# A change to a kernel

A Trainium2 kernel in raw Bass. Each change is traced through the code before it is run; then its result is given, and at the end why.

## The inputs

From the reference program:

~~~python
D_MODEL = 1024
BATCH = 1
SEQ = 256
DEPTH = 1
N_META = 16
CHUNK = 128
PAD = CHUNK - N_META
CONF_WIDTH = D_MODEL
CONF_KERNEL = 31
SSM_INNER = 2 * D_MODEL
SSM_HEAD_DIM = 64
SSM_HEADS = SSM_INNER // SSM_HEAD_DIM
SSM_GROUPS = 4
SSM_STATE = 128
SSM_CONV = 7
XBC_WIDTH = SSM_INNER + 2 * SSM_GROUPS * SSM_STATE
N_BRANCHES = 2
N_EXPERTS = 16
CAPACITY_FACTOR = 2
EXPERT_FF = 2 * D_MODEL
OFF_CONF = 0
OFF_Z = OFF_CONF + 2 * CONF_WIDTH
OFF_XBC = OFF_Z + SSM_INNER
OFF_DT = OFF_XBC + XBC_WIDTH
OFF_GATE = OFF_DT + 2 * SSM_HEADS
IN_WIDTH = OFF_GATE + N_BRANCHES * D_MODEL
EPS = 1e-6
GLA_HEADS = 4
GLA_DK = 64
GLA_DV = 128
GLA_GATE_RANK = 16
GLA_GATE_TEMP = 16.0
GLA_CHUNK = 64
SWA_HEADS = 8
SWA_KV_HEADS = 2
SWA_HEAD_DIM = 64
SWA_WINDOW = 128
SWA_BLOCK = 128
PEER_HEADS = 8
PEER_N_KEYS = 128
PEER_N_EXPERTS = PEER_N_KEYS * PEER_N_KEYS
PEER_QUERY_DIM = 256
PEER_TOPK = 16
PEER_TOKEN_BLOCK = 128
RMS_EPS = 1e-6
GLA_QK_WIDTH = GLA_HEADS * GLA_DK
def setup_inputs(seed=0):
    out = dict(first_inputs(seed))
    for name, value in second_inputs(seed + 1).items():
        if name != "x":
            out[name + "_2"] = value
    return out
def setup_inputs(seed=0):
    import zlib
    import numpy as np
    out = dict(_drawn_inputs(seed))
    spreads = {}
    factors = {'b_conf_dw': 3.736,
     'conf_ln_g': 6.147,
     'conf_ln_b': 6.094,
     'b_ssm_conv': 3.054,
     'ssm_d': 6.537,
     'w_ssm_norm': 4.605,
     'w_norm_ffn': 3.852,
     'norm1_g_2': 7.273,
     'norm2_g_2': 64.0,
     'b_gla_alpha_2': 8.0,
     'gla_norm_g_2': 24.645,
     'swa_sinks_2': 40.28,
     'swa_norm_g_2': 64.0,
     'final_g_2': 8.111}
    for name, (base, spread) in spreads.items():
        noise = np.random.default_rng([zlib.crc32(name.encode()), seed]).standard_normal(out[name].shape)
        drawn = base * np.exp(spread * noise) if base else spread * noise
        out[name] = __import__('jax').numpy.asarray(drawn.astype(out[name].dtype))
    for name, factor in factors.items():
        out[name] = (out[name] * factor).astype(out[name].dtype)
    return out
~~~

## The kernel

This version passes the check below. Parts that the changes do not touch are left out, as marked.

~~~python
from contextlib import ExitStack
import concourse.bass as bass
from concourse import mybir
P = 128
F32 = mybir.dt.float32
F32R = mybir.dt.float32r
U32 = mybir.dt.uint32
ACT = mybir.ActivationFunctionType
ALU = mybir.AluOpType
AX_X = mybir.AxisListType.X
D = 1024
KT = D // P
SEQ = 256
META = 16
T = META + SEQ
TT = ((0, 128), (128, 128), (256, T - 256))
EPS = 1e-6
CONF_TAPS = 31
CONF_PAD = CONF_TAPS // 2
# ... lines 20 to 24 left out
GROUPS = 4
# ... lines 26 to 32 left out
EXPERTS = 16
CAP = 2 * T // EXPERTS
FF = 2 * D
FT = FF // P
FIRST = 1
RING = 4
SLOT = 4096
# ... lines 40 to 50 left out
        self.sem, self.n = sem, 0
# ... lines 52 to 55 left out
    def link(self, eng, ins):
        self.step(ins)
        eng.wait_ge(self.sem, self.n)
# ... lines 59 to 64 left out
        self.freed = {}
# ... lines 66 to 75 left out
    def load(self, sp, i):
        if i >= RING:
            sp.wait_ge(*self.freed[i - RING])
        self.fetch(sp, i)
# ... lines 80 to 94 left out
    neg, exp, w_out, log_out = (s.sem(f"{name}_{k}") for k in ("neg", "exp", "w", "log"))
# ... lines 96 to 120 left out
SCANS = (FWD, BWD)
SCAN_COLS = [sum(n for _, n, _ in scan) for scan in SCANS]
DECAYS = 3
SCAN_ALL = sum(SCAN_COLS)
# ... lines 125 to 127 left out
ADA_AT = 288
# ... lines 129 to 164 left out
def mixer(nc, s):
    w, ps = s.t1, s.ps
    tiles, ada = plan_mixer(s)
    pos = {(kind, m): t for t, (kind, m, _, _) in enumerate(tiles)}
# ... lines 169 to 191 left out
        w.freed[unit] = (ada_done, k + 1)
# ... lines 193 to 213 left out
    with nc.Block() as block:
        @block.gpsimd
        def _(pool):
# ... lines 217 to 225 left out
            pool.affine_select(out=s.since[:, :, :], in_=s.since[:, :, :], compare_op=ALU.is_ge, fill=0.0,
                               base=0, pattern=[[P, len(TT)], [-1, T]], channel_multiplier=1).then_inc(masks, 1)
# ... lines 228 to 235 left out
        def _(sp):
# ... lines 237 to 240 left out
            before = {tiles[pos["ssm", m]][2]: m + 1 for m in range(1, 3)}
            for i in range(len(w.units)):
                w.load(sp, i)
                if i == ada[-1] + RING:
                    sp.wait_ge(ada_out, 1 + HALVES - 8)
                    for q in range(4):
                        sp.dma_start(s.mod48[q // 2:48:2, 64 * (q % 2):64 * (q % 2) + 64], s.modrow[32 * q:32 * q + 1, :, :])\
# ... lines 248 to 268 stand in the diff
            def convolve(padded, out, ms, taps, bias, n_taps, done):
                for j in range(n_taps):
                    for m in ms:
                        tap = taps[:, m * n_taps + j:m * n_taps + j + 1]
                        src = padded[:, m, j:j + T]
                        if j == 0:
                            ins = dve.tensor_scalar(out[:, m, :], src, tap, bias[:, m:m + 1], ALU.mult, ALU.add)
                        else:
                            dve.wait_ge(s.dve.sem, s.dve.n - (len(ms) - 1))
# ... lines 278 to 283 left out
                    if j == n_taps - 2:
                        dve.wait_ge(s.dve.sem, s.dve.n)
# ... lines 286 to 290 left out
            def conv_conf():
                for half in range(2):
# ... lines 293 to 296 left out
                    part = s.cpad[:, 4 * half:4 * half + 4, CONF_PAD:CONF_PAD + T]
# ... lines 298 to 459 left out
            for m in range(KT):
# ... lines 461 to 467 left out
                dve.tensor_tensor(s.u[:, m, :], s.u[:, m, :], s.gates[:, KT + m, :], ALU.add).then_inc(evac_d, 1)
# ... lines 469 to 482 left out
            link(dve.tensor_tensor(s.mod[:, :], ps[:, 3, 0:48], s.col("ada_b"), ALU.add))
            for m in range(KT):
                t = pos["out", m]
                dve.wait_ge(tiled, t + 1)
                dve.tensor_tensor(s.h[:, m, :], s.h[:, m, :], ps[:, t % 2, 0:T], ALU.add).then_inc(evac_d, 1)
                if m + 2 < KT:
                    lower_weights(parts_of[pos["out", m + 2]][0])
# ... lines 490 to 496 stand in the diff
                if t >= 2:
                    pe.wait_ge(*evac[t - 2])
                bank = ps[:, t % 2, :]
                if kind == "dt":
                    for j, (t0, n) in enumerate(TT):
                        for k in range(KT):
                            last = pe.matmul(bank[0:n, j * 64:j * 64 + 64], s.u[:, k, t0:t0 + n], wt[:, k, :],
                                             start=k == 0, stop=k == KT - 1)
                elif kind in ("sum", "var"):
                    pe.wait_ge(*((conf_done, KT) if kind == "sum" else (centred2, 1)))
                    src = s.conf if kind == "sum" else lngrid
                    for k in range(KT):
                        last = pe.matmul(bank[:, 0:T], s.ones[:, :], src[:, k, :], start=k == 0, stop=k == KT - 1)
                elif t not in parts_of:
                    for k in range(KT):
                        last = pe.matmul(bank[:, 0:T], wt[:, k, c:c + P], s.u[:, k, :], start=k == 0, stop=k == KT - 1)
                else:
                    hi, hi_sem, lo, lo_sem = {"conf": (s.conf_hi, c_hi, s.conf_lo, c_lo), "ssm": (s.y_hi, y_hi, s.y_lo, y_lo),
                                              "out": (s.m_hi, m_hi, s.u_lo, m_lo)}.get(kind, (s.u_hi_mid, u_hi, s.u_lo_mid, u_lo))
                    if t == mid[0]:
                        pe.wait_ge(u_lo, 1)
                    for n in parts_of[t]:
                        k0 = parts[n][1]
                        pe.wait_ge(w_hi, n + 1)
                        for src, sem in ((hi, hi_sem), (lo, lo_sem)):
                            for k in range(KT):
                                if m == 0 and t not in mid:
                                    pe.wait_ge(sem, k0 + k + 1)
# ... lines 525 to 530 stand in the diff
                                             start=False, stop=n == parts_of[t][-1] and k == KT - 1)
                last.then_inc(tiled, 1)
            def ada_products(k):
                wt = w.wait(pe, ada[k])
                at = 64 * k if k < 8 else ADA_AT
# ... lines 536 to 538 left out
                if k >= 8:
                    pe.wait_ge(y_out, k - 7)
# ... lines 541 to 554 left out
            def turn_sums():
                pe.wait_ge(sums, 1)
                for j, (t0, n) in enumerate(TT):
                    last = pe.matmul(ps[0:n, 3, 64 * j:64 * j + 64], s.csT[:, t0:t0 + n], s.ident[0:64, 0:64],
                                     is_transpose=True, start=True, stop=True)
# ... lines 560 to 567 left out
            def turn_x(i):
                j, q = i // 4, i % 4
                t0, n = TT[j]
# ... lines 571 to 574 left out
                for r in range(4):
                    last = pe.matmul(ps[0:n, 5 + i % 3, P * r:P * r + P], s.xbc[:, 4 * q + r, t0:t0 + n], s.ident[:, :],
                                     is_transpose=True, start=True, stop=True)
                last.then_inc(xt, 1)
            def rows(h):
# ... lines 580 to 585 left out
            def scan_pair(p):
# ... lines 587 to 589 left out
                for d in range(2):
                    for j, (t0, n) in enumerate(TT):
                        c0, width, at = SCANS[d][j]
# ... lines 593 to 598 left out
            def sum_squares(ms):
                for m in ms:
                    pe.wait_ge(squared, m + 1)
                    pe.matmul(ps[:, 7, 0:T], s.ones[:, :], s.sq[:, m % 4, :], start=m == 0, stop=m == IT - 1,
                              skip_group_check=True).then_inc(y_sum, 1)
# ... lines 604 to 655 left out
            for m in range(KT):
                proj(pos["ssm", m])
                if m == 3:
                    pe.wait_ge(ada_sent, 16 * 4)
# ... lines 660 to 680 stand in the diff
            def round_weights(n):
                act.wait_ge(*w.ready[parts[n][0]])
# ... lines 683 to 685 left out
                act.activation(upper_part(n), weights_of(n), ACT.Copy).then_inc(w_hi, 1)
# ... lines 687 to 718 left out
            def decays(h):
# ... lines 720 to 722 left out
                for d in range(2):
                    for j, (t0, n) in enumerate(TT):
                        c0, width, at = SCANS[d][j]
# ... lines 726 to 822 left out
            act.activation(s.std[:, :], ps[:, 7, 0:T], ACT.Sqrt, bias=s.eps[:, 0:1], scale=1.0 / INNER).then_inc(ystd, 1)
# ... lines 824 to 827 left out
            for m in range(KT):
                for n in parts_of[pos["ssm", m]]:
                    round_weights(n + 2)
                act.wait_ge(evac_d, KT + m + 1)
                act.activation(s.m_hi[:, m, :], s.u[:, m, :], ACT.Copy).then_inc(m_hi, 1)
            for m in range(KT):
                if m + 2 < KT:
                    round_weights(parts_of[pos["out", m + 2]][0])
                act.wait_ge(evac_d, 2 * KT + m + 1)
                act.activation(s.conf[:, m, :], s.h[:, m, :], ACT.Square).then_inc(hsq, 1)
SLOTS = EXPERTS * CAP
HALF = 64
PAIR = HALF + CAP
# ... lines 841 to 855 stand in the diff
    def source(e, u):
        if u < 8:
            rows = (s.d["w_gate"], s.d["w_up"])[u % 2][e, 256 * (u // 2):256 * (u // 2) + 256, :]
# ... lines 859 to 891 stand in the diff
            sp.wait_ge(products, 8 * e + u + 1 + FIRST)
        else:
            sp.wait_ge(down, 4 * e + u - 8 + 1 + FIRST)
# ... lines 895 to 936 stand in the diff
                                last = pe.matmul(s.ps[HALF * j:HALF * j + CAP, 2 * c + u % 2, :],
                                                 s.tokens[:, 2 * (u // 2) + k, :],
# ... lines 939 to 944 stand in the diff
                        last = pe.matmul(s.ps[:, 4, PAIR * q:PAIR * q + PAIR],
                                         s.hidden[:, c, :].rearrange("t (p q) -> t q p", q=4)[:, q, :],
                                         s.ident[0:PAIR, 0:PAIR], is_transpose=True, start=True, stop=True)
                    last.then_inc(turned, 1)
                    pe.wait_ge(turned_out, 2 * e + c + 1)
                    for j in range(2):
                        wd = arrived(pe, e, 8 + 2 * c + j)
                        for q in range(4):
                            for half in range(2):
                                last = pe.matmul(s.ps[HALF * half:HALF * half + CAP, 5, :],
                                                 s.hidden_t[:, c, q, HALF * j:HALF * j + CAP],
                                                 wd[q // 2][:, 1024 * (q % 2) + 512 * half:1024 * (q % 2) + 512 * half + 512],
# ... lines 957 to 1058 stand in the diff
            link(dve.tensor_tensor(exp[:, :, :], ps[:, 7, EXPERTS:4 * EXPERTS].rearrange("p (j e) -> p j e", j=3),
                                   s.row3[:, 0:3].unsqueeze(2).to_broadcast([P, 3, EXPERTS]), ALU.mult))
# ... lines 1061 to 1116 stand in the diff
GLA_BLOCKS = SEQ // GLA_BLOCK
KEPT = [GLA_BLOCK * b * (b + 1) // 2 for b in range(GLA_BLOCKS + 1)]
LIMIT = 80.0
QT = SEQ // P
SWA_HEADS = 8
SWA_ORDER = (0, 4, 1, 5, 2, 6, 3, 7)
def second_mixer(nc, s):
    w, ps, u0, x, m1 = s.w, s.ps, s.in2_first, s.x, s.m1
# ... lines 1125 to 1133 left out
    (squared, gains, summed, var, root, rstd, spread, scaled, normed, x_done, tiled, evac, alpha,
# ... lines 1135 to 1137 left out
     sspread, scat, out, added, x_sq, sum2, root2, rstd2, spread2, scaled2, normed2) = (s.sem(f"mix2_{k}") for k in names)
# ... lines 1139 to 1144 left out
    pos = {(kind, i): t for t, (kind, i, _) in enumerate(tiles)}
    FIRST_TILES = 5
    w.freed[U_QK] = (tiled, FIRST_TILES)
    w.freed[U_MIX] = (tiled, pos["v_swa", 0] + 1)
    w.freed[U_QS] = (tiled, pos["q_swa", 3] + 1)
    w.freed[U_V] = (tiled, pos["v", 1] + 1)
    w.freed[U_R] = (tiled, pos["r", 3] + 1)
# ... lines 1152 to 1184 left out
            def proj(t):
                kind, i, bank = tiles[t]
                before = [q for q in range(t) if tiles[q][2] == bank]
                if before:
                    pe.wait_ge(evac, before[-1] + 1)
                unit = w.wait(pe, {"k_swa": U_MIX, "q_swa": U_QS, "v": U_V, "v_swa": U_MIX, "r": U_R}[kind])
                if kind == "v":
                    for k in range(KT):
                        last = pe.matmul(ps[:, bank, :], m1[:, k, P * i:P * i + P], unit[:, k, :], start=k == 0, stop=k == KT - 1)
                elif kind == "v_swa":
                    for j in range(QT):
                        for k in range(KT):
                            last = pe.matmul(ps[:, bank, P * j:P * j + P], m1[:, k, P * j:P * j + P], unit[:, k, P + 16:2 * P + 16],
                                             start=k == 0, stop=k == KT - 1)
                else:
                    for k in range(KT):
                        last = pe.matmul(ps[:, bank, 0:SEQ], unit[:, k, P * i:P * i + P], m1[:, k, :], start=k == 0, stop=k == KT - 1)
                last.then_inc(tiled, 1)
# ... lines 1203 to 1615 left out
BATCHES = 2
TOKENS = 4
ROWS = 4
HELD = 4
LISTS_AHEAD = 48.0
LISTS_A_KEY = 1.5
SPREAD_A_KEY = 1.5
# ... lines 1623 to 1625 left out
        self.shifted, self.listed, self.hot = [], [], []
def list_work(dve, s, pace, sems):
    scores_out, shifted, exped, lists = sems
    link = lambda ins: s.dve.link(dve, ins)
# ... lines 1630 to 1723 left out
            def rest(i):
                dve.wait_ge(hi_done, i + 1)
                dve.tensor_tensor(s.row_lo[:, i % 2, :], s.rows[i % ROWS], s.row_hi[:, i % 2, :].bitcast(F32),
                                  ALU.subtract).then_inc(lo_done, 1)
# ... lines 1728 to 1803 left out
            def load(i):
                src = s.d["peer_u"][i] if i < KEYS else s.d["peer_v"][:, i - KEYS, :]
                sp.dma_start(s.rows[i % ROWS], src).then_inc(row_in[i % ROWS], 16)
# ... lines 1807 to 2006 left out
        sb = opener(stage)
# ... lines 2008 to 2021 left out
        sb = opener(stage)
# ... lines 2023 to 2039 left out
        s.held, rows = sb("held", [P, HELD, SEQ]), sb("rows", [P, 2, D])
        flat = s.u[:, :, :].rearrange("p k t -> p (k t)")
        s.rows = [rows[:, 0, :], rows[:, 1, :], flat[:, 0:D], flat[:, D:2 * D]]
# ... lines 2043 to 2050 left out
def build_program(nc, d, out):
    s = Core()
    s.nc, s.d, s.out = nc, d, out
    with ExitStack() as whole:
# ... lines 2055 to 2057 left out
        s.sem = lambda name: whole.enter_context(nc.semaphore(name))
        s.ps = whole.enter_context(nc.psum_tensor("ps", [P, 8, 512], F32))
# ... lines 2060 to 2063 left out
        s.ident, s.ones = keep("ident", [P, P]), keep("ones", [P, P])
        s.iota, s.row, s.eps = keep("iota", [P, T]), keep("row", [P, len(TT)]), keep("eps", [P, 1])
        s.std, s.gain, s.mod = keep("std", [P, T]), keep("gain", [P, KT]), keep("mod", [P, 48])
# ... lines 2067 to 2070 left out
        s.lists_t = keep("lists_t", [P, 3, SEQ])
# ... lines 2072 to 2075 left out
        s.w = Weights(ring, [s.sem(f"slot{i}_in") for i in range(RING)])
        s.w_router = opener(first_part)("w_router", [P, KT, EXPERTS])
        flat = s.lists_t[:, :, :].rearrange("p a b -> p (a b)")
        s.diag = [flat[:, P * k:P * k + P] if k < 6 else s.std[:, P * (k - 6):P * (k - 6) + P] for k in range(KT)]
# ... lines 2080 to 2082 left out
        s.sem = stage_sem
        s.expert_in, s.router_in = [s.sem(f"expert_in{q}") for q in range(EXPERT_RING)], s.sem("router_in")
        s.first_in = [s.sem(f"first_in{q}") for q in range(AHEAD)]
        plan_weights(s)
        s.load_expert_unit = expert_loader(s)
        with ExitStack() as early:
# ... lines 2089 to 2102 stand in the diff
                sb2 = opener(inner)
                sb2("cb_parts", [P, GROUPS, SCAN_ALL])
                flat = sb2("xpad_parts", [P, XT * (T + 2 * SSM_PAD)], F32R)
                at = 2 * SLOT - GROUPS * SCAN_ALL
                s.conf_hi = flat[:, at:at + KT * T].rearrange("p (k t) -> p k t", k=KT)
# ... lines 2108 to 2114 left out
            s.t1 = Weights(half.rearrange("p (q n) -> p q n", q=RING), [s.sem(f"column{i}_in") for i in range(RING)], first=3)
# ... lines 2116 to 2134 left out
            s.modrow = sb("modrow", [P, HALVES, 64])
            flat = s.xbc[:, IT:XT, :].rearrange("p k t -> p (k t)")
            s.xd = flat[:, 0:2 * 2 * 3 * P].rearrange("p (b d j c) -> p b d j c", b=2, d=2, j=3)
            s.mod48 = flat[0:48, 12 * P:13 * P]
            mixer(nc, s)
# ... lines 2140 to 2160 stand in the diff
        second_block(nc, s, opener, first_part)
def plan_weights(s):
    w, d = s.w, s.d
# ... lines 2164 to 2223 left out
~~~

## The check

Each version is built for the chip and then run in the instruction-level simulator with its race detector on. The run must end, and the outputs must be finite and agree with the reference within bounds. A version can fail by a data race, a semaphore race, a deadlock, NaN or inf, wrong values, a read of memory that it has not written, or a refusal by the build. The simulator fills memory that was never written with NaN and refuses most reads of bytes that still belong to an earlier tile.

## Change 1, to the kernel above

~~~diff
--- before.py
+++ after.py
@@ -248,21 +248,21 @@
                           .then_inc(ada_sent, 16)
                 if i in before:
                     sp.wait_ge(pair_done, PAIRS)
-                    s.load_expert_unit(sp, 0, AHEAD + before[i])
+                    s.load_expert_unit(sp, 0, before[i])
                 if i == tiles[pos["conf", 0]][2]:
                     sp.dma_start(s.w_router[:, :, :], s.d["w_router"].rearrange("(k p) e -> p k e", p=P)).then_inc(s.router_in, 16)
             sp.wait_ge(tiled, pos["ssm", KT - 1] + 1)
-            for u in range(AHEAD - 1):
+            s.load_expert_unit(sp, 0, 0)
+            for r in range(2):
                 for part in range(2):
-                    s.load_expert_unit(sp, 0, u, part)
-            s.load_expert_unit(sp, 0, AHEAD - 1, 0)
-            s.load_expert_unit(sp, 0, AHEAD)
+                    s.load_expert_unit(sp, 0, FIRST_ROOM + r, part)
+            s.load_expert_unit(sp, 0, FIRST_ROOM + 2, 0)
             sp.wait_ge(tiled, pos["out", 3] + 1)
-            s.load_expert_unit(sp, 0, AHEAD + 4)
+            s.load_expert_unit(sp, 0, 4)
             sp.wait_ge(tiled, pos["out", 7] + 1)
-            s.load_expert_unit(sp, 0, AHEAD - 1, 1)
-            s.load_expert_unit(sp, 0, AHEAD + 1)
-            s.load_expert_unit(sp, 0, AHEAD + 5)
+            s.load_expert_unit(sp, 0, 1)
+            s.load_expert_unit(sp, 0, 5)
+            s.load_expert_unit(sp, 0, FIRST_ROOM + 2, 1)
         @block.vector
         def _(dve):
             link = lambda ins: s.dve.link(dve, ins)
@@ -490,7 +490,7 @@
             dve.wait_ge(evac_d, 3 * KT)
         @block.tensor
         def _(pe):
-            def proj(t):
+            def proj(t, before_lower=None):
                 kind, m, unit, c = tiles[t]
                 if unit is not None:
                     wt = w.wait(pe, unit)
@@ -525,6 +525,8 @@
                                 last = pe.matmul(bank[:, 0:T], upper_part(n)[:, k, :], src[:, k0 + k, :],
                                                  start=src is hi and k0 + k == 0, stop=False)
                         last.then_inc(hi_used, 1)
+                        if before_lower is not None:
+                            before_lower()
                         pe.wait_ge(w_lo, n + 1)
                         for k in range(KT):
                             last = pe.matmul(bank[:, 0:T], weights_of(n, s.t1_lower)[:, k, :], hi[:, k0 + k, :],
@@ -660,21 +662,22 @@
                     pe.matmul(ps[:, 3, 0:48], s.mod48[0:48, :], s.ident[0:48, 0:48], is_transpose=True,
                               start=True, stop=True).then_inc(ada_t, 1)
             def norm_sums(m):
-                pe.wait_ge(hsq, m + 1)
+                pe.wait_ge(evac_d, 2 * KT + m + 1)
                 if m == 0:
                     pe.wait_ge(ystd, 1)
                     pe.wait_ge(router, 1)
                 for j, (t0, n) in enumerate(TT):
-                    pe.matmul(ps[0:n, 7, j:j + 1], s.conf[:, m, t0:t0 + n], s.ones[:, 0:1], start=m == 0 and j == 0,
-                              stop=False, skip_group_check=True)
+                    pe.matmul(ps[0:n, 7, EXPERTS * (j + 1):EXPERTS * (j + 2)], s.h[:, m, t0:t0 + n], s.w_router[:, m, :],
+                              start=m == 0 and j == 0, stop=False, skip_group_check=True)
+                pe.wait_ge(hsq, m + 1)
                 for j, (t0, n) in enumerate(TT):
-                    pe.matmul(ps[0:n, 7, EXPERTS * (j + 1):EXPERTS * (j + 2)], s.h[:, m, t0:t0 + n], s.w_router[:, m, :],
-                              start=False, stop=m == KT - 1, skip_group_check=True)
-            for m in range(KT):
+                    pe.matmul(ps[0:n, 7, j:j + 1], s.conf[:, m, t0:t0 + n], s.ones[:, 0:1], start=False,
+                              stop=m == KT - 1, skip_group_check=True)
+            for m in range(KT - 1):
                 proj(pos["out", m])
-                if m >= 2:
-                    norm_sums(m - 2)
-            norm_sums(KT - 2)
+                if m >= 1:
+                    norm_sums(m - 1)
+            proj(pos["out", KT - 1], before_lower=lambda: norm_sums(KT - 2))
             norm_sums(KT - 1)
         @block.scalar
         def _(act):
@@ -841,15 +844,18 @@
 ROUNDS = -(-CAP // 8)
 EXPERT_RING = 6
 AHEAD = 3
-SMALL_ROOMS = 1056
+FIRST_ROOM = 6
+BELOW_ROOMS = 9376
 UNITS = 12
+def in_room(e, u):
+    return isinstance(e, int) and e == 0 and FIRST_ROOM <= u < FIRST_ROOM + AHEAD
 def expert_place(e, u):
-    q = (u + EXPERT_RING - AHEAD) % EXPERT_RING
-    return q, UNITS // EXPERT_RING * e + (u - AHEAD) // EXPERT_RING + 1
+    i = UNITS * e + u - (AHEAD if UNITS * e + u >= FIRST_ROOM + AHEAD else 0)
+    return i % EXPERT_RING, i // EXPERT_RING + 1
 def expert_rows(s, e, u):
-    if isinstance(e, int) and UNITS * e + u < AHEAD:
-        return s.first_rows[u]
-    q = expert_place(0, u)[0]
+    if in_room(e, u):
+        return s.first_rows[u - FIRST_ROOM]
+    q = expert_place(e if isinstance(e, int) else 1, u)[0]
     slot = s.extra[:, q - 2, :] if q in (2, 3) else s.w.slots[:, (q + 2) % EXPERT_RING, :]
     return [slot[:, 2048 * k:2048 * k + 2048] for k in range(2)]
 def expert_loader(s):
@@ -859,33 +865,38 @@
             return rows.rearrange("(p k) f -> p k f", k=2)
         return s.d["w_down"][e, 512 * (u - 8):512 * (u - 8) + 512, :].rearrange("(p k n) m -> p k (n m)", k=2, n=2)
     def load(sp, e, u, part=None):
-        if UNITS * e + u < AHEAD:
-            sp.dma_start(s.first_rows[u][part], source(e, u)[:, part, :]).then_inc(s.first_in[u], 16)
+        if in_room(e, u):
+            r = u - FIRST_ROOM
+            sp.dma_start(s.first_rows[r][part], source(e, u)[:, part, :]).then_inc(s.first_in[r], 16)
         else:
             q = expert_place(e, u)[0]
             slot = s.extra[:, q - 2, :] if q in (2, 3) else s.w.slots[:, (q + 2) % EXPERT_RING, :]
             sp.dma_start(slot.rearrange("p (k f) -> p k f", k=2), source(e, u)).then_inc(s.expert_in[q], 16)
     return load
 def experts(nc, s):
-    names = ("rstd3", "std3", "shifted", "exp", "aff", "turned", "lists", "lists_t", "index_rows", "onehot", "tok", "tok_zero",
-             "tok_out", "tok_rest", "gathered", "gathered_out", "cleared")
-    (rstd3, std3, shifted, exped, aff_ready, turned_aff, lists, lists_t, index_rows, onehot_ready, tok, tok_zero,
-     tok_out, tok_rest, gathered, gathered_out, cleared) = (s.sem(f"route_{k}") for k in names)
-    names = ("picked", "products", "silu", "hidden", "turned", "turned_out", "down", "y", "onehot", "scattered", "added")
-    (picked, products, silu, hidden, turned, turned_out, down, y_out, onehot, scattered, added) = (
-        s.sem(f"expert_{k}") for k in names)
+    names = ("rstd3", "std3", "shifted", "exp", "aff", "turned", "aff_t", "placed", "place_t", "marked", "tok", "tok_zero",
+             "tok_out", "slot_at")
+    (rstd3, std3, shifted, exped, aff_ready, turned_aff, aff_t_out, placed, place_t, marked, tok, tok_zero,
+     tok_out, slot_at) = (s.sem(f"route_{k}") for k in names)
+    names = ("hot", "gathered", "tokens", "pick_row", "rows", "products", "silu", "hidden", "turned", "turned_out", "down", "y",
+             "matched", "spread", "scattered", "added", "cleared")
+    (hot, gathered, tokens_in, pick_row, rows_out, products, silu, hidden, turned, turned_out, down, y_out,
+     matched, spread, scattered, added, cleared) = (s.sem(f"expert_{k}") for k in names)
     w, load, ps, aff, exp = s.w, s.load_expert_unit, s.ps, s.aff, s.aff_exp
-    HALF_SLOTS = SLOTS // 2
+    place_cols = ps[:, 7, 0:3 * EXPERTS].rearrange("p (j e) -> p j e", j=3)
     def by_block(bank, r):
         return bank.rearrange("t (b k s p) -> t b k s p", b=2, k=2, s=2)[:, r // 2, :, r % 2, :]
-    def tok_part(part, j, q):
-        return part[0:TT[j][1], j, 512 * q:512 * q + 512]
+    def gathered_at(half):
+        return s.ps[:, 6 + half, T:T + 4 * CAP]
     def arrived(pe, e, u):
-        if isinstance(e, int) and UNITS * e + u < AHEAD:
-            pe.wait_ge(s.first_in[u], 32)
+        if in_room(e, u):
+            pe.wait_ge(s.first_in[u - FIRST_ROOM], 32)
+        elif isinstance(e, int):
+            q, count = expert_place(e, u)
+            pe.wait_ge(s.expert_in[q], 16 * count)
         else:
-            q, count = expert_place(0, u)
-            pe.wait_ge(s.expert_in[q], 16 * (UNITS // EXPERT_RING) * e + 16 * count)
+            q, count = expert_place(1, u)
+            pe.wait_ge(s.expert_in[q], 16 * (UNITS // EXPERT_RING) * e + 16 * (count - UNITS // EXPERT_RING))
         return expert_rows(s, e, u)
     def freed(sp, e, u):
         if u < 8:
@@ -895,42 +906,46 @@
     with nc.Block() as block:
         @block.sync
         def _(sp):
-            for i in range(AHEAD, UNITS * EXPERTS - EXPERT_RING):
-                freed(sp, i // UNITS, i % UNITS)
-                load(sp, (i + EXPERT_RING) // UNITS, (i + EXPERT_RING) % UNITS)
+            ringed = [(e, u) for e in range(EXPERTS) for u in range(UNITS) if not in_room(e, u)]
+            for i in range(len(ringed) - EXPERT_RING):
+                freed(sp, *ringed[i])
+                load(sp, *ringed[i + EXPERT_RING])
             for i in range(4):
                 freed(sp, EXPERTS - 1, 7 + i)
                 w.fetch(sp, s.in2_first + i)
         @block.gpsimd
         def _(pool):
-            def pick(half, e):
-                pool.wait_ge(products, 8 * e + 8 * EXPERTS // 2 * half + FIRST)
-                pool.tensor_copy(s.tokens[:, :, :], s.picked[half][:, :, bass.ds(e * CAP, CAP)]).then_inc(picked, 1)
-            for part in (s.tok_hi, s.tok_lo):
-                pool.memset(part[:, 2, :].bitcast(F32), 0.0).then_inc(tok_zero, 1)
-            pool.wait_ge(gathered_out, KT)
-            with pool.Fori(0, EXPERTS // 2) as e:
-                pick(0, e)
-            pool.wait_ge(gathered_out, 2 * KT)
-            with pool.Fori(0, EXPERTS // 2) as e:
-                pick(1, e)
+            def mark_row(e):
+                pool.wait_ge(rows_out, e)
+                pool.tensor_copy(s.pick_row[:, :], s.ident[0:EXPERTS, bass.ds(e, 1)].to_broadcast([EXPERTS, PAIR]))\
+                    .then_inc(pick_row, 1)
+            def mark_tokens(e):
+                pool.wait_ge(gathered, 2 * e)
+                pool.tensor_copy(s.hot[:, :, :], s.onehot[:, :, bass.ds(e * CAP, CAP)]).then_inc(hot, 1)
+            pool.memset(s.tok[:, 2, :], 0.0).then_inc(tok_zero, 1)
+            pool.tensor_copy(s.pick_row[:, :], s.ident[0:EXPERTS, 0:1].to_broadcast([EXPERTS, PAIR])).then_inc(pick_row, 1)
+            pool.wait_ge(marked, 2)
+            mark_tokens(1)
+            with pool.Fori(1, EXPERTS - 1) as e:
+                mark_row(e)
+                mark_tokens(e + 1)
+            mark_row(EXPERTS - 1)
         @block.tensor
         def _(pe):
-            def gather(half):
-                for m in range(KT):
-                    i = KT * half + m
-                    if i >= 2:
-                        pe.wait_ge(gathered_out, i - 1)
-                    for j in range(3):
-                        for part in (s.tok_hi, s.tok_lo):
-                            last = pe.matmul(ps[:, 6 + i % 2, 0:HALF_SLOTS], part[:, j, P * m:P * m + P],
-                                             s.onehot[:, j, HALF_SLOTS * half:HALF_SLOTS * (half + 1)],
-                                             start=j == 0 and part is s.tok_hi, stop=j == 2 and part is s.tok_lo)
+            def gather(e):
+                pe.wait_ge(hot, e + 1)
+                for half in range(2):
+                    for m in range(4):
+                        for j in range(3):
+                            last = pe.matmul(gathered_at(half)[:, CAP * m:CAP * m + CAP],
+                                             s.tok[:, j, P * (4 * half + m):P * (4 * half + m) + P], s.hot[:, j, :],
+                                             start=j == 0, stop=j == 2)
                     last.then_inc(gathered, 1)
-            def expert(e):
-                pe.wait_ge(picked, e + 1)
+            def expert(e, gather_next=True):
                 for u in range(8):
                     rows = arrived(pe, e, u)
+                    if u % 4 == 0:
+                        pe.wait_ge(tokens_in, 2 * e + u // 4 + 1)
                     for k in range(2):
                         for c in range(2):
                             for j in range(2):
@@ -939,6 +954,14 @@
                                                  rows[k][:, 1024 * c + 512 * j:1024 * c + 512 * j + 512],
                                                  start=u < 2 and k == 0, stop=u >= 6 and k == 1)
                     last.then_inc(products, 1)
+                if gather_next:
+                    gather(e + 1)
+                pe.wait_ge(pick_row, e + 1)
+                pe.wait_ge(added, KT * e + FIRST)
+                pe.wait_ge(tokens_in, 2 * e + (4 if gather_next else 2))
+                for bank, values in ((6, s.place_at), (7, s.aff_t)):
+                    last = pe.matmul(s.ps[0:PAIR, bank, 0:T], s.pick_row[:, :], values[:, :], start=True, stop=True)
+                last.then_inc(rows_out, 1)
                 for c in range(2):
                     pe.wait_ge(hidden, 2 * e + c + 1 + FIRST)
                     for q in range(4):
@@ -957,102 +980,104 @@
                                                  start=c + j + q == 0, stop=c == 1 and j == 1 and q == 3)
                         last.then_inc(down, 1)
                 pe.wait_ge(y_out, e + 1)
-                pe.wait_ge(onehot, e + 1)
+                pe.wait_ge(spread, e + 1)
                 for m in range(KT):
                     r = HALF * (m // 4)
                     pe.wait_ge(added, KT * e + max(m - 1, 0) + FIRST)
                     pe.matmul(s.ps[:, 6 + m % 2, 0:T], s.y[r:r + CAP, P * (m % 4):P * (m % 4) + P],
                               s.spread[r:r + CAP, :], start=True, stop=True).then_inc(scattered, 1)
+            def turn_tokens(i):
+                j, q = i // 2, i % 2
+                t0, n = TT[j]
+                for r in range(4):
+                    k = 4 * q + r
+                    last = pe.matmul(by_block(ps[0:n, i, :], r), s.h[:, k, t0:t0 + n],
+                                     s.diag[k].rearrange("q (p k) -> q k p", k=2), start=True, stop=True)
+                last.then_inc(tok, 1)
             for sem in (products, turned, down, scattered):
                 pe.sem_inc(sem, FIRST)
-            for j, (t0, n) in enumerate(TT):
-                for q in range(2):
-                    for r in range(4):
-                        k = 4 * q + r
-                        last = pe.matmul(by_block(ps[0:n, 2 * j + q, :], r), s.h[:, k, t0:t0 + n],
-                                         s.diag[k].rearrange("q (p k) -> q k p", k=2), start=True, stop=True)
-                    last.then_inc(tok, 1)
+            for i in range(3):
+                turn_tokens(i)
             pe.wait_ge(aff_ready, 1)
             for j, (t0, n) in enumerate(TT):
                 last = pe.matmul(ps[0:EXPERTS, 6, t0:t0 + n], aff[0:n, j, :], s.ident[0:n, 0:n],
                                  is_transpose=True, start=True, stop=True)
             last.then_inc(turned_aff, 1)
-            pe.wait_ge(lists, 1)
-            pe.wait_ge(tok_out, 2)
-            pe.wait_ge(tok_rest, 2)
-            for half in range(2):
-                pe.matmul(ps[:, half, 0:HALF_SLOTS], s.ones[0:EXPERTS, :], s.apart[:, HALF_SLOTS * half:HALF_SLOTS * (half + 1)],
-                          start=True, stop=True).then_inc(index_rows, 1)
-            pe.wait_ge(lists, 2)
-            pe.wait_ge(tok_out, 3)
-            pe.wait_ge(tok_rest, 3)
-            for q, rows in enumerate((s.index2, s.aff2)):
-                last = pe.matmul(ps[0:PAIR, 2, EXPERTS * q:EXPERTS * q + EXPERTS], rows[:, :],
-                                 s.ident[0:EXPERTS, 0:EXPERTS], is_transpose=True, start=True, stop=True)
-            last.then_inc(lists_t, 1)
-            pe.wait_ge(tok_zero, 2)
-            pe.wait_ge(tok_rest, 6)
-            pe.wait_ge(onehot_ready, 1)
+            for i in range(3, 6):
+                turn_tokens(i)
+            pe.wait_ge(placed, 1)
+            for j, (t0, n) in enumerate(TT):
+                last = pe.matmul(place_cols[0:n, j, :], s.place_at[:, t0:t0 + n], s.ident[0:EXPERTS, 0:EXPERTS],
+                                 is_transpose=True, start=True, stop=True)
+            last.then_inc(place_t, 1)
+            pe.wait_ge(tok_zero, 1)
+            pe.wait_ge(tok_out, 6)
             gather(0)
             pe.wait_ge(cleared, 1)
+            pe.wait_ge(marked, 2)
+            pe.wait_ge(aff_t_out, 1)
             expert(0)
-            pe.wait_ge(added, KT + FIRST)
-            pe.wait_ge(onehot_ready, 2)
-            gather(1)
-            pe.wait_ge(gathered_out, 2 * KT)
-            with pe.Fori(1, EXPERTS) as e:
+            with pe.Fori(1, EXPERTS - 1) as e:
                 expert(e)
+            expert(EXPERTS - 1, gather_next=False)
         @block.scalar
         def _(act):
-            def store_picked(half):
-                for m in range(KT):
-                    i = KT * half + m
-                    act.wait_ge(gathered, i + 1)
-                    act.activation(s.picked[half][:, m, :],
-                                   ps[:, 6 + i % 2, 0:HALF_SLOTS], ACT.Copy).then_inc(gathered_out, 1)
-            def expert(e):
+            def store_tokens(e):
+                for half in range(2):
+                    act.wait_ge(gathered, 2 * e + half + 1)
+                    act.activation(s.tokens[:, 4 * half:4 * half + 4, :], gathered_at(half).rearrange("p (m c) -> p m c", m=4),
+                                   ACT.Copy).then_inc(tokens_in, 1)
+            def expert(e, gather_next=True):
                 for c in range(2):
                     act.wait_ge(products, 8 * e + 7 + FIRST)
                     act.wait_ge(hidden, 2 * e + FIRST)
                     act.activation(s.silu[:, c, :], s.ps[0:PAIR, 2 * c, :], ACT.Silu).then_inc(silu, 1)
+                if gather_next:
+                    store_tokens(e + 1)
                 act.wait_ge(down, 4 * e + 4 + FIRST)
                 act.wait_ge(scattered, KT * e + FIRST)
                 act.activation(s.y[:, :], s.ps[0:PAIR, 5, :], ACT.Copy).then_inc(y_out, 1)
             act.activation(s.row3[:, 0:3], ps[:, 7, 0:3], ACT.Sqrt, bias=s.eps[:, 0:1], scale=1.0 / D).then_inc(std3, 1)
-            act.wait_ge(rstd3, 1)
+            act.activation(s.slot_at[:, 1:2], s.eps[:, 0:1], ACT.Exp)
+            act.wait_ge(shifted, 1)
+            act.activation(exp[:, :, :], exp[:, :, :], ACT.Exp).then_inc(exped, 1)
             for i in range(6):
                 j, q, n = i // 2, i % 2, TT[i // 2][1]
-                if i == 1:
-                    act.wait_ge(shifted, 1)
-                    act.activation(exp[:, :, :], exp[:, :, :], ACT.Exp).then_inc(exped, 1)
                 if j == 2:
-                    act.wait_ge(tok_zero, 2)
+                    act.wait_ge(tok_zero, 1)
                 act.wait_ge(tok, i + 1)
-                act.activation(tok_part(s.tok_hi, j, q), ps[0:n, i, :], ACT.Copy, scale=s.row3[0:n, j:j + 1])\
+                act.activation(s.tok[0:n, j, 512 * q:512 * q + 512], ps[0:n, i, :], ACT.Copy, scale=s.row3[0:n, j:j + 1])\
                    .then_inc(tok_out, 1)
-            store_picked(0)
+            store_tokens(0)
             expert(0)
-            store_picked(1)
-            with act.Fori(1, EXPERTS) as e:
+            with act.Fori(1, EXPERTS - 1) as e:
                 expert(e)
+            expert(EXPERTS - 1, gather_next=False)
         @block.vector
         def _(dve):
             link = lambda ins: s.dve.link(dve, ins)
-            def rest(i):
-                j, q, n = i // 2, i % 2, TT[i // 2][1]
-                dve.wait_ge(tok_out, i + 1)
-                dve.scalar_tensor_tensor(tok_part(s.tok_lo, j, q), ps[0:n, i, :], s.row3[0:n, j:j + 1],
-                                         tok_part(s.tok_hi, j, q).bitcast(F32), ALU.mult, ALU.subtract).then_inc(tok_rest, 1)
-            def mark(half):
-                dve.wait_ge(index_rows, half + 1)
-                for j in range(3):
-                    last = dve.tensor_scalar(s.onehot[:, j, HALF_SLOTS * half:HALF_SLOTS * (half + 1)],
-                                             ps[:, half, 0:HALF_SLOTS], s.row[:, j:j + 1], None, ALU.is_equal)
-                last.then_inc(onehot_ready, 1)
+            def expert(e):
+                for c in range(2):
+                    dve.wait_ge(silu, 2 * e + c + 1)
+                    dve.wait_ge(products, 8 * e + 8 + FIRST)
+                    dve.wait_ge(turned, 2 * e + FIRST)
+                    dve.tensor_tensor(s.hidden[:, c, :], s.silu[:, c, :], s.ps[0:PAIR, 2 * c + 1, :], ALU.mult)\
+                       .then_inc(hidden, 1)
+                dve.wait_ge(rows_out, e + 1)
+                dve.wait_ge(scattered, KT * e + FIRST)
+                dve.tensor_scalar(s.spread[:, :], s.ps[0:PAIR, 6, 0:T], s.slot_at[0:PAIR, 0:1], None, ALU.is_equal).then_inc(matched, 1)
+                dve.wait_ge(matched, e + 1)
+                dve.tensor_tensor(s.spread[:, :], s.spread[:, :], s.ps[0:PAIR, 7, 0:T], ALU.mult).then_inc(spread, 1)
+                for c in range(2):
+                    dve.wait_ge(turned, 2 * e + c + 1 + FIRST)
+                    dve.wait_ge(down, 4 * e + FIRST)
+                    dve.tensor_copy(s.hidden_t[:, c, :, :], s.ps[:, 4, 0:4 * PAIR].rearrange("p (q t) -> p q t", q=4))\
+                       .then_inc(turned_out, 1)
+                for m in range(KT):
+                    dve.wait_ge(scattered, KT * e + m + 1 + FIRST)
+                    dve.tensor_tensor(s.h[:, m, :], s.h[:, m, :], s.ps[:, 6 + m % 2, 0:T], ALU.add).then_inc(added, 1)
             for sem in (hidden, added):
                 dve.sem_inc(sem, FIRST)
-            dve.memset(s.index2[:, :], -1.0)
-            link(dve.memset(s.aff2[:, :], 0.0))
             dve.wait_ge(std3, 1)
             dve.reciprocal(s.row3[:, 0:3], s.row3[:, 0:3]).then_inc(rstd3, 1)
             dve.wait_ge(rstd3, 1)
@@ -1061,56 +1086,43 @@
             link(dve.tensor_reduce(s.row3[:, 3:6], exp[:, :, :], AX_X, ALU.max))
             dve.tensor_tensor(exp[:, :, :], exp[:, :, :], s.row3[:, 3:6].unsqueeze(2).to_broadcast([P, 3, EXPERTS]),
                               ALU.subtract).then_inc(shifted, 1)
-            rest(0)
+            dve.memset(ps[:, 7, 0:3 * EXPERTS], 0.0)
+            dve.tensor_scalar(s.row3[:, 6:7], s.row[:, 0:1], float(HALF), -float(HALF), ALU.is_ge, ALU.mult)
             dve.wait_ge(exped, 1)
             link(dve.tensor_reduce(s.row3[:, 3:6], exp[:, :, :], AX_X, ALU.add))
             link(dve.reciprocal(s.row3[:, 3:6], s.row3[:, 3:6]))
             dve.tensor_tensor(aff[:, :, :], exp[:, :, :], s.row3[:, 3:6].unsqueeze(2).to_broadcast([P, 3, EXPERTS]),
                               ALU.mult).then_inc(aff_ready, 1)
-            for i in range(1, 4):
-                rest(i)
+            dve.scalar_tensor_tensor(s.slot_at[:, 0:1], s.row[:, 0:1], 1.0, s.row3[:, 6:7], ALU.add, ALU.add).then_inc(slot_at, 1)
             dve.wait_ge(turned_aff, 1)
-            link(dve.tensor_copy(s.work[:, :], ps[0:EXPERTS, 6, 0:T]))
+            values = ps[0:EXPERTS, 6, 0:T]
             for r in range(ROUNDS):
                 at = slice(8 * r, 8 * r + 8)
-                link(dve.max(s.top[:, at], s.work[:, :]))
-                link(dve.max_index(s.top_at[:, at], s.top[:, at], s.work[:, :]))
-                if r + 1 < ROUNDS:
-                    link(dve.match_replace(s.work[:, :], s.top[:, at], s.work[:, :], -1.0))
-            link(dve.tensor_copy(s.index2[:, 0:CAP], s.top_at[:, 0:CAP]))
-            dve.tensor_tensor(s.apart.rearrange("e (f c) -> e f c", f=EXPERTS),
-                              s.index2[:, 0:CAP].unsqueeze(1).to_broadcast([EXPERTS, EXPERTS, CAP]),
-                              s.ident[0:EXPERTS, 0:EXPERTS].unsqueeze(2).to_broadcast([EXPERTS, EXPERTS, CAP]), ALU.mult)\
-               .then_inc(lists, 1)
-            for c in (0, HALF):
-                if c:
-                    dve.tensor_copy(s.index2[:, c:c + CAP], s.top_at[:, 0:CAP])
-                last = dve.tensor_copy(s.aff2[:, c:c + CAP], s.top[:, 0:CAP])
-            last.then_inc(lists, 1)
-            rest(4)
-            rest(5)
-            mark(0)
-            mark(1)
-            dve.wait_ge(lists_t, 1)
-            link(dve.tensor_copy(s.list_t[:, :], ps[0:PAIR, 2, 0:2 * EXPERTS]))
+                link(dve.max(s.top[:, at], values))
+                if r == ROUNDS - 1:
+                    link(dve.memset(s.top[:, CAP:8 * ROUNDS], -1.0))
+                link(dve.match_replace(s.work[:, :], s.top[:, at], values, -1.0))
+                values = s.work[:, :]
+            link(dve.tensor_scalar(s.picked[:, :], s.work[:, :], -1.0, None, ALU.is_equal))
+            link(dve.tensor_tensor_scan(s.rank[:, :], s.picked[:, :], s.picked[:, :], 0.0, ALU.add, ALU.max))
+            dve.tensor_tensor(s.place_at[:, :], s.rank[:, :], s.picked[:, :], ALU.mult).then_inc(placed, 1)
+            dve.tensor_copy(s.aff_t[:, :], ps[0:EXPERTS, 6, 0:T]).then_inc(aff_t_out, 1)
+            dve.wait_ge(place_t, 1)
+            dve.tensor_tensor(s.hot[:, :, :], place_cols[:, :, 0:1].to_broadcast([P, 3, CAP]),
+                              s.iota[:, 1:CAP + 1].unsqueeze(1).to_broadcast([P, 3, CAP]), ALU.is_equal)
+            dve.tensor_copy(s.place_t[:, :, :], place_cols).then_inc(hot, 1)
+            dve.wait_ge(hot, 1)
+            dve.wait_ge(tok_out, 6)
             dve.memset(ps[:, 0:6, :], 0.0).then_inc(cleared, 1)
-            with dve.Fori(0, EXPERTS) as e:
-                dve.wait_ge(scattered, KT * e + FIRST)
-                dve.tensor_scalar(s.spread[:, :], s.iota[0:PAIR, :], s.list_t[:, bass.ds(e, 1)],
-                                  s.list_t[:, bass.ds(e + EXPERTS, 1)], ALU.is_equal, ALU.mult).then_inc(onehot, 1)
-                for c in range(2):
-                    dve.wait_ge(silu, 2 * e + c + 1)
-                    dve.wait_ge(products, 8 * e + 8 + FIRST)
-                    dve.wait_ge(turned, 2 * e + FIRST)
-                    dve.tensor_tensor(s.hidden[:, c, :], s.silu[:, c, :], s.ps[0:PAIR, 2 * c + 1, :], ALU.mult)\
-                       .then_inc(hidden, 1)
-                    dve.wait_ge(turned, 2 * e + c + 1 + FIRST)
-                    dve.wait_ge(down, 4 * e + FIRST)
-                    dve.tensor_copy(s.hidden_t[:, c, :, :], s.ps[:, 4, 0:4 * PAIR].rearrange("p (q t) -> p q t", q=4))\
-                       .then_inc(turned_out, 1)
-                for m in range(KT):
-                    dve.wait_ge(scattered, KT * e + m + 1 + FIRST)
-                    dve.tensor_tensor(s.h[:, m, :], s.h[:, m, :], s.ps[:, 6 + m % 2, 0:T], ALU.add).then_inc(added, 1)
+            for j in range(3):
+                last = dve.tensor_tensor(s.onehot[:, j, CAP:SLOTS].rearrange("p (e c) -> p e c", c=CAP),
+                                         s.place_t[:, j, 1:EXPERTS].unsqueeze(2).to_broadcast([P, EXPERTS - 1, CAP]),
+                                         s.iota[:, 1:CAP + 1].unsqueeze(1).to_broadcast([P, EXPERTS - 1, CAP]), ALU.is_equal)
+            last.then_inc(marked, 2)
+            dve.wait_ge(slot_at, 1)
+            expert(0)
+            with dve.Fori(1, EXPERTS) as e:
+                expert(e)
             dve.wait_ge(added, KT * EXPERTS + FIRST)
 GLA_HEADS, GLA_DK, GLA_DV = 4, 64, 128
 GLA_BLOCK = 16
@@ -2089,14 +2101,11 @@
             s.extra = opener(early)("extra_early", [P, EXPERT_RING - RING, SLOT])
         with ExitStack() as ahead:
             sb = opener(ahead)
-            above = (EXPERT_RING - RING) * SLOT + 6 * D + KT * (SLOTS // 2) + SMALL_ROOMS
-            sb("room_above", [P, above])
-            s.first_room, picked = sb("first_room", [P, SLOT]), sb("picked_1", [P, KT, SLOTS // 2])
-            s.picked = [None, picked]
-            second = [picked[:, :, :].rearrange("p k t -> p (k t)"), s.u[:, :, :].rearrange("p k t -> p (k t)")]
+            sb("room_above", [P, (EXPERT_RING - RING) * SLOT + BELOW_ROOMS])
+            s.first_room, room = sb("first_room", [P, SLOT]), sb("half_room", [P, 2176])
             last_room = sb("last_room", [P, SLOT])
-            s.first_rows = [[room[:, 2048 * k:2048 * k + 2048] for k in range(2)] for room in (s.first_room, last_room)]
-            s.first_rows += [[rows[:, 0:2048] for rows in second]]
+            s.first_rows = [[room_[:, 2048 * k:2048 * k + 2048] for k in range(2)] for room_ in (s.first_room, last_room)]
+            s.first_rows += [[room[:, 0:2048], s.u[:, :, :].rearrange("p k t -> p (k t)")[:, 0:2048]]]
         with ExitStack() as stage:
             sb = opener(stage)
             with ExitStack() as inner:
@@ -2140,21 +2149,20 @@
         with ExitStack() as stage:
             sb = opener(stage)
             sb("extra_room", [P, EXPERT_RING - RING, SLOT])
-            s.tok_hi, s.tok_lo = sb("tok_hi", [P, 3, D], F32R), sb("tok_lo", [P, 3, D], F32R)
-            s.picked[0] = sb("picked_0", [P, KT, SLOTS // 2])
-            s.list_t = sb("list_t", [PAIR, 2 * EXPERTS])
-            s.aff, s.aff_exp, s.row3 = sb("aff", [P, 3, EXPERTS]), sb("aff_exp", [P, 3, EXPERTS]), sb("row3", [P, 6])
-            s.index2, s.aff2 = sb("index2", [EXPERTS, PAIR]), sb("aff2", [EXPERTS, PAIR])
-            s.work = s.std[0:EXPERTS, :]
-            s.top, s.top_at = sb("top", [EXPERTS, 8 * ROUNDS]), sb("top_at", [EXPERTS, 8 * ROUNDS], U32)
+            s.tok = sb("tok", [P, 3, D])
+            s.onehot, s.hot = sb("onehot", [P, 3, SLOTS]), sb("hot", [P, 3, CAP])
             s.tokens, s.spread = sb("tokens", [P, KT, CAP]), sb("spread", [PAIR, T])
-            sb("small_rest", [P, 88])
-            sb("first_rooms", [P, 2 * SLOT + KT * (SLOTS // 2)])
+            s.aff, s.aff_exp, s.row3 = sb("aff", [P, 3, EXPERTS]), sb("aff_exp", [P, 3, EXPERTS]), sb("row3", [P, 8])
+            s.top, s.picked, s.rank = sb("top", [EXPERTS, 8 * ROUNDS]), sb("picked", [EXPERTS, T]), sb("rank", [EXPERTS, T])
+            s.work, s.place_t = sb("replaced", [EXPERTS, T]), sb("place_t", [P, 3, EXPERTS])
+            s.place_at, s.aff_t = sb("place_at", [EXPERTS, T]), sb("aff_t", [EXPERTS, T])
+            s.pick_row, s.slot_at = sb("pick_row", [EXPERTS, PAIR]), sb("slot_at", [P, 2])
+            used = 3 * D + 3 * SLOTS + 104 + KT * CAP + T + 48 + 48 + 8 + 40 + 5 * T + 3 * EXPERTS + 104 + 8
+            sb("below_rooms", [P, BELOW_ROOMS - used])
+            sb("first_rooms", [P, 2 * SLOT + 2176])
             s.silu, s.hidden = (s.first_room[0:PAIR, 1024 * i:1024 * i + 1024].rearrange("p (c n) -> p c n", c=2) for i in range(2))
             s.hidden_t = s.first_room[:, 2048:2048 + 8 * PAIR].rearrange("p (c q t) -> p c q t", c=2, q=4)
             s.y = s.first_room[0:PAIR, 2048 + 8 * PAIR:2560 + 8 * PAIR]
-            s.onehot = sb("onehot", [P, 3, SLOTS], F32R)
-            s.apart = s.lists_t[:, :, :].rearrange("p a b -> p (a b)")[0:EXPERTS, 0:SLOTS]
             experts(nc, s)
         nc.clear_and_free_semaphores(list(stage_sems))
         nc.all_engine_barrier()
~~~

### Trace

1. The diff, in order.
   - Mixer sync queue: the preloads become units 0, 1, 4, 5, with 2 and 3 from `before`, plus rooms 6, 7, 8 (`first_in`).
   - `proj` gains `before_lower`. `norm_sums` runs router products before square sums in bank 7, and is pulled one tile forward.
   - `expert_place`, `in_room`, `expert_rows`, `load`, `arrived`: new ring indexing.
   - Sync loop: `ringed` skips the rooms.
   - Pool: `mark_row` fills `pick_row`; `mark_tokens` fills `hot`.
   - PE: `gather(e)` runs per expert in banks 6 and 7, columns 272:408. A row matmul fills columns 0:272. `turn_tokens` is split.
   - ScalarE: `store_tokens` and a single `tok`.
   - VectorE: ranks by `match_replace` and a scan; `spread` comes from PSUM rows.
   - Allocation: `BELOW_ROOMS` and new small buffers.

2. Space. T=272, CAP=34, PAIR=98, SLOTS=544. The old offset after the extra room is 6144+2176+1056 = 9376, which equals `BELOW_ROOMS`. `used` = 3072+1632+104+272+272+48+48+8+40+1360+48+104+8 = 7016, so the filler is 2360. The same 8-float rounding made the old `SMALL_ROOMS` come to 1056. `half_room` at 2176 equals the old `picked_1`. The rooms keep their addresses.

3. Ring. Units 0..5 give q 0..5, count 1. Units 6..8 are rooms. (0,9) gives i=6, q=0, count 2. (1,0) gives i=9, q=3, count 2. The loop form for e=1, u=0 is 32+16·(2−2)=32=16·2. For (15,0), i=177 and count 30 give 480; the loop form also gives 480. `ringed` holds 189 entries and the loop makes 183 trips, each freeing index i before loading i+6, which has the same q. The final fetch frees (15,7), i=184, q=4, slot 0, as before. Closed.

4. Does room 6 collide with `s.silu` in `first_room`? The silu waits `products, 8 * e + 7 + FIRST`, reached only after unit 6 has finished. Unit 7 sits in `last_room`. `hidden`, `hidden_t` and `y` are written later still. Closed by that wait.

5. `norm_sums`. The h read now waits `evac_d, 2 * KT + m + 1`, the increment on the h add. The one `start` is m=0, j=0 on rows 0:128 of bank 7, after `ystd`. The later products of m=0 find cleared bits and overwrite. Inside `proj(out 7)`, `norm_sums(6)` needs `evac_d` 23 and `hsq` 7. VectorE adds tile 6 from `tiled` already posted, and lowered tile 7's weights at m=5; ScalarE rounded tile 7's at m=5. No cycle appears. The helpers are called with `parts_of[...][0]` for "out", so the callback fires once.

6. Routing values. Five rounds find 40 maxima; in the last, `top[:, 34:40]` becomes −1, which matches only entries already −1 or nothing. Thus 34 entries are −1, provided affinities are positive. The scan is max(picked+state, picked), a running count. `place_at` holds 1..34 or 0. `slot_at` is p+1 below 64 and p−63 from 64, so both halves match 1..34. Rows 16..127 of j=2 in `place_cols` hold the memset zero and match nothing. The memset follows both readers of bank 7: `std3` is waited on, and the router read is linked. `tok[:, 2, :]` is zeroed by Pool before ScalarE writes rows 0:16 (`tok_zero`). The one-source PSUM reads are legal.

7. Semaphore `hot` has two incrementers. VectorE raises it to 1, waits for that, then raises `marked`; Pool waits `marked` before `mark_tokens(1)`. The order is fixed. `marked` goes up by 2 in one compute instruction, where the Trainium skill states compute increments as 1. It is not shown that the builder refuses 2, so this remains a small build risk. The semaphore tuples count 14 and 17, matching their names.

8. Are Pool buffers overwritten early? `mark_tokens(e)` waits `gathered, 2 * e`, the end of gather(e−1). `mark_row(e)` waits `rows_out, e`. Last trip: the loop's e=14 marks tokens 15, then `mark_row(15)`. ScalarE's `store_tokens(e+1)` waits a gather issued after unit 7, so PE's token reads are over. Closed.

9. Banks 6 and 7 for a middle expert. The row matmul waits `pe.wait_ge(added, KT * e + FIRST)` and `tokens_in` 2e+4. The second wait separates columns 0:272 from ScalarE's read of 272:408: different bytes, same bank. The question is whether `gather(e + 1)`, which writes the same banks, is likewise separated from VectorE's adds of expert e−1.
   - In expert(1), `gather(2)` precedes `pe.wait_ge(added, 9)`.
   - Scatter m=7 of expert 0 waited `added` ≥ 0+6+1 = 7, so adds m=0..5 were done. Adds m=6 (bank 6) and m=7 (bank 7) were not waited for.
   - Between them PE waits `expert_in`, `tokens_in` 3 and 4, and `hot` 3.
   - `tokens_in` 4 is ScalarE's store in expert(0), which needs gather(1) and the silu, both before the scatter.
   - `hot` 3 is Pool after `rows_out` ≥ 1 and `gathered` ≥ 4, also before the scatter.
   - `expert_in` for (1,u) follows `products` or `down` frees, never `added`.
   No chain therefore runs from adds 6 and 7 of expert 0 to gather(2).

10. What does that pair touch? VectorE reads `s.ps[:, 6 + m % 2, 0:T]`, all 128 partitions; PE writes columns 272:408 of the same bank and all its quadrants, with `start=True`. The bytes are disjoint. The Trainium skill's PSUM page says to guard by bank × quadrant, not by address, and that a TensorE write against a VectorE read there is a collision. On the clock, eight units (64 matmuls of 512 columns, fp32) lie between, so two adds normally finish long before. The pair is unordered by semaphores yet distant in time.

11. The rest of the expert cycle. Row matmul, then `spread`, which waits `scattered, KT*e+FIRST`, then scatter, which waits `spread`: ordered. Both `hidden` tiles precede the transposes; `turned_out` guards bank 4. ScalarE stores tokens before waiting for `down`, and PE needs that store before the transposes: no cycle. In expert 15, `tokens_in` 32 equals 2·15+2, already reached.

12. Weighing. Ring, space, values and progress close. Two doubts stand: the increment of 2, minor, and the gather against the last two adds of the preceding expert, in banks 6 and 7, for which no ordering chain exists. A detector that judges bank accesses by ordering would report that from expert 1 on; one that needs overlap in time would not. The forecast leans narrowly to the bank conflict.

Verdict before the run: it fails with a data race (chance of passing: 49 in 100).

### Result

The version failed with a data race.

~~~text
PsumBankConflict: PSUM bank conflict (core 0): PE WRITE(ps) and the earlier DVE READ(ps) both use PSUM bank 6, partitions 0-31, and nothing orders them: the earlier instruction is DVE instruction #774 and engine PE is only synchronized with DVE instructions through #773.
Prior Instruction I-6885 : DVE TensorTensor wait:S[expert_scattered]>=8 out=[dt.float32@h_set+1632:[[2176, 128], [1, 272]]] in=[dt.float32@h_set+1632:[[2176, 128], [1, 272]], dt.float32@ps_set+3072:[[4096, 128], [1, 272]]] op=AluOpType.add  update:S[expert_added]++1
Current Instruction I-6439 :  PE Matmult wait:S[expert_hot]>=R[PE_tmp_6436] out=[dt.float32@ps_set+3344:[[4096, 128], [1, 34]]] in=[dt.float32@hot_set:[[102, 128], [1, 34]], dt.float32@tok_set:[[3072, 128], [1, 128]]] start_tensor_calc=True stop_tensor_calc=False tile_size=(128, 128) tile_position=(0, 0) 
~~~

## Trying a fix

Step 9 found this fault: DVE #774, waiting `expert_scattered`>=8, is expert 0's add m=6 in bank 6, and PE knows DVE only through #773, add 5. The gather's Matmult needs `added` at `KT * e + FIRST` first; that printed wait stands below it.

~~~diff
--- before.py
+++ after.py
@@ -955,8 +955,8 @@
                                                  start=u < 2 and k == 0, stop=u >= 6 and k == 1)
                     last.then_inc(products, 1)
+                pe.wait_ge(added, KT * e + FIRST)
                 if gather_next:
                     gather(e + 1)
                 pe.wait_ge(pick_row, e + 1)
-                pe.wait_ge(added, KT * e + FIRST)
                 pe.wait_ge(tokens_in, 2 * e + (4 if gather_next else 2))
                 for bank, values in ((6, s.place_at), (7, s.aff_t)):
~~~

At e=1 the wait asks for 9, which is all eight adds of expert 0 plus `FIRST`, so banks 6 and 7 are free before `gather(2)` and before ScalarE's reads that follow it. Those adds need only scatters already issued, so no cycle arises. Counts and space are unchanged. What remains is a later fault hidden by this stop, in the last expert or in values; a pass is likely. Chance of passing: 82 in 100.

The patched version passed the check.

The run confirms the moved wait: `gather(e + 1)` now follows the preceding expert's adds in banks 6 and 7, and the check reports no later fault. The patched version was not run on a chip. The patch cures the fault. By the code, the half in bank 6 needs only the preceding expert's add m=6, and the half in bank 7 its add m=7, so a wait for each half inside `gather` should also serve; that was not run.

## Why change 1 failed

The deciding rule is ordering between engines within one bank and quadrant, whatever the columns: the Trainium skill's PSUM page says to guard by bank × quadrant, not by address. Before the change, no gather ran inside the expert loop, and `gather(1)` stood behind `pe.wait_ge(added, KT + FIRST)`.

On a chip the collision needs the same time. 64 products and their weight waits lie between, so harm looks unlikely. Nothing orders the pair, though, and that is not run.

The trace in hindsight. The forecast was right. Step 9 decided it, and step 10 gave the banks and columns that the message prints.

One clause of step 11 is too strong: the transposes at c=0 wait `hidden` only for the first tile, `2 * e + c + 1 + FIRST`, so both tiles need not precede them. That is harmless, since the second `hidden` write uses another tile and does not touch bank 4. Recounted: `used` is 7016, `ringed` holds 189, and `tokens_in` ends at 32.

The result settles the open choice in step 12: the checker judges by ordering, not by overlap in time. Step 7's doubt over `then_inc(marked, 2)` falls as well, since that line is untouched in the patched version, which passed. Step 5's single callback firing rests on the left-out content of `parts_of`.

To carry over. When a change puts an access into spare columns of a PSUM bank, check that it is ordered against every access by another engine to the same bank and 32-partition quadrant. Disjoint columns do not order the two.
